# Expert stage: semaphore clears moved into the main block, and the last tiles' tensor-engine order rearranged

A Trainium2 kernel in raw Bass, reviewed for correctness before it was run.

## The reference

~~~python
import math
import jax, jax.numpy as jnp
from jax import lax
import numpy as np
D_MODEL = 1024
BATCH = 1
SEQ = 1024
DEPTH = 1
DEC_BATCH = 8
DEC_SEQ = 8
PAST_LEN = 2048
PAGE_SIZE = 128
HEAD_DIM = 64
H_DIFF = 4
H_SB = 8
DIFF_W = H_DIFF * 2 * HEAD_DIM
SB_W = H_SB * HEAD_DIM
MIX_W = DIFF_W + SB_W
N_BUCKETS = 32
MAX_DISTANCE = 128
N_GROUPS = 4
EXPERTS_PER_GROUP = 4
TOP_K_INNER = 2
D_EXPERT = 256
Q_BLOCK = 128
NORM_EPS = 1e-6
SUBLN_EPS = 1e-5
kernel_name = 'hymba_diffattn_stickbreak_hmoe_step'
def lambda_init(layer):
    return 0.8 - 0.6 * math.exp(-0.3 * layer)
def rms_norm(x, g, eps=NORM_EPS):
    xf = x.astype(jnp.float32)
    y = xf * lax.rsqrt(jnp.mean(xf * xf, axis=-1, keepdims=True) + eps)
    return (y * g.astype(jnp.float32)).astype(x.dtype)
def project(h, w_in):
    B, T, _ = h.shape
    p = h @ w_in
    qd, kd, vd, qs, ks, vs = jnp.split(
        p, [DIFF_W, 2 * DIFF_W, 3 * DIFF_W, 3 * DIFF_W + SB_W, 3 * DIFF_W + 2 * SB_W], axis=-1)
    rd = lambda a: a.reshape(B, T, H_DIFF, 2 * HEAD_DIM)
    rs = lambda a: a.reshape(B, T, H_SB, HEAD_DIM)
    return rd(qd), rd(kd), rd(vd), rs(qs), rs(ks), rs(vs)
def rel_bucket(rel):
    n = jnp.maximum(-rel, 0)
    max_exact = N_BUCKETS // 2
    nf = jnp.maximum(n, 1).astype(jnp.float32)
    large = max_exact + (jnp.log(nf / max_exact) / math.log(MAX_DISTANCE / max_exact)
                         * (N_BUCKETS - max_exact)).astype(jnp.int32)
    large = jnp.minimum(large, N_BUCKETS - 1)
    return jnp.where(n < max_exact, n, large)
def diff_attention(q, k, v, q_pos, k_pos, rel_bias, lam, subln_g, lam_init):
    B, Tq, H, _ = q.shape
    Tk = k.shape[1]
    qf = q.astype(jnp.float32).reshape(B, Tq, H, 2, HEAD_DIM)
    kf = k.astype(jnp.float32).reshape(B, Tk, H, 2, HEAD_DIM)
    s = jnp.einsum('bqhcd,bkhcd->bchqk', qf, kf) * (HEAD_DIM ** -0.5)
    bias = jnp.transpose(rel_bias.astype(jnp.float32)[rel_bucket(k_pos[None, :] - q_pos[:, None])],
                         (2, 0, 1))
    mask = k_pos[None, :] <= q_pos[:, None]
    s = jnp.where(mask, s + bias, -jnp.inf)
    p = jax.nn.softmax(s, axis=-1)
    w = p[:, 0] - lam * p[:, 1]
    o = jnp.einsum('bhqk,bkhe->bqhe', w, v.astype(jnp.float32))
    o = o * lax.rsqrt(jnp.mean(o * o, axis=-1, keepdims=True) + SUBLN_EPS)
    o = o * subln_g.astype(jnp.float32) * (1.0 - lam_init)
    return o.reshape(B, Tq, H * 2 * HEAD_DIM)
def stick_breaking_attention(q, k, v, q_pos, k_pos):
    B, Tq, H, _ = q.shape
    z = jnp.einsum('bqhd,bkhd->bhqk', q.astype(jnp.float32), k.astype(jnp.float32)) * (HEAD_DIM ** -0.5)
    mask = k_pos[None, :] < q_pos[:, None]
    log_beta = jax.nn.log_sigmoid(z)
    log_rest = jnp.where(mask, jax.nn.log_sigmoid(-z), 0.0)
    suffix = lax.cumsum(log_rest, axis=3, reverse=True) - log_rest
    a = jnp.where(mask, jnp.exp(log_beta + suffix), 0.0)
    o = jnp.einsum('bhqk,bkhd->bqhd', a, v.astype(jnp.float32))
    return o.reshape(B, Tq, H * HEAD_DIM)
def mix(qd, qs, q_pos, kd, vd, ks, vs, k_pos, rel_bias, lam, subln_g, lam_init):
    od = diff_attention(qd, kd, vd, q_pos, k_pos, rel_bias, lam, subln_g, lam_init)
    osb = stick_breaking_attention(qs, ks, vs, q_pos, k_pos)
    return jnp.concatenate([od, osb], axis=-1)
def hmoe(x, w_group, b_group, w_erouter, b_erouter, w_gate, w_up, w_down):
    B, T, D = x.shape
    xt = x.reshape(B * T, D)
    xf = xt.astype(jnp.float32)
    gl = xf @ w_group.astype(jnp.float32) + b_group.astype(jnp.float32)
    pg = jax.nn.softmax(gl, axis=-1)
    g = jnp.argmax(gl, axis=-1)
    pg_sel = jnp.take_along_axis(pg, g[:, None], axis=1)[:, 0]
    el = jnp.einsum('nd,dge->nge', xf, w_erouter.astype(jnp.float32)) + b_erouter.astype(jnp.float32)
    el_g = jnp.take_along_axis(el, g[:, None, None], axis=1)[:, 0]
    tv, ti = lax.top_k(el_g, TOP_K_INNER)
    wi = jax.nn.softmax(tv, axis=-1)
    inner = jnp.einsum('nk,nke->ne', wi, jax.nn.one_hot(ti, EXPERTS_PER_GROUP, dtype=jnp.float32))
    gates = pg_sel[:, None, None] * jax.nn.one_hot(g, N_GROUPS, dtype=jnp.float32)[:, :, None] * inner[:, None, :]
    a = jax.nn.silu(jnp.einsum('nd,gedf->ngef', xt, w_gate)) * jnp.einsum('nd,gedf->ngef', xt, w_up)
    y = jnp.einsum('ngef,gefd->nd', a * gates[..., None].astype(a.dtype), w_down)
    return y.reshape(B, T, D).astype(x.dtype)
def setup_inputs(seed: int = 0) -> dict:
    key = jax.random.key(seed)
    ks = jax.random.split(key, 24)
    n_pages = PAST_LEN // PAGE_SIZE
    n_pool = (DEC_BATCH * n_pages * 5) // 4
    nrm = lambda k, s, sc: jax.random.normal(k, s, jnp.float32) * sc
    page_table = jax.random.permutation(ks[0], n_pool)[:DEC_BATCH * n_pages].reshape(DEC_BATCH, n_pages).astype(jnp.int32)
    return {
        'x_prompt': nrm(ks[1], (BATCH, SEQ, D_MODEL), 1.0),
        'x_sample': nrm(ks[2], (DEC_BATCH, DEC_SEQ, D_MODEL), 1.0),
        'cache_kv_diff': nrm(ks[3], (n_pool, PAGE_SIZE, DEPTH, 2, H_DIFF, 2 * HEAD_DIM), 1.0),
        'cache_kv_sb': nrm(ks[4], (n_pool, PAGE_SIZE, DEPTH, 2, H_SB, HEAD_DIM), 1.0),
        'page_table': page_table,
        'rel_bias': nrm(ks[5], (N_BUCKETS, H_DIFF), 0.5),
        'g_mix': 1.0 + nrm(ks[6], (DEPTH, D_MODEL), 0.02),
        'w_in': nrm(ks[7], (DEPTH, D_MODEL, 3 * MIX_W), D_MODEL ** -0.5),
        'lambda_q1': nrm(ks[8], (DEPTH, HEAD_DIM), 0.1),
        'lambda_k1': nrm(ks[9], (DEPTH, HEAD_DIM), 0.1),
        'lambda_q2': nrm(ks[10], (DEPTH, HEAD_DIM), 0.1),
        'lambda_k2': nrm(ks[11], (DEPTH, HEAD_DIM), 0.1),
        'subln_g': 1.0 + nrm(ks[12], (DEPTH, 2 * HEAD_DIM), 0.02),
        'w_out': nrm(ks[13], (DEPTH, MIX_W, D_MODEL), MIX_W ** -0.5),
        'g_ffn': 1.0 + nrm(ks[14], (DEPTH, D_MODEL), 0.02),
        'w_group': nrm(ks[15], (DEPTH, D_MODEL, N_GROUPS), D_MODEL ** -0.5),
        'b_group': nrm(ks[16], (DEPTH, N_GROUPS), 0.01),
        'w_erouter': nrm(ks[17], (DEPTH, D_MODEL, N_GROUPS, EXPERTS_PER_GROUP), D_MODEL ** -0.5),
        'b_erouter': nrm(ks[18], (DEPTH, N_GROUPS, EXPERTS_PER_GROUP), 0.01),
        'w_gate': nrm(ks[19], (DEPTH, N_GROUPS, EXPERTS_PER_GROUP, D_MODEL, D_EXPERT), D_MODEL ** -0.5),
        'w_up': nrm(ks[20], (DEPTH, N_GROUPS, EXPERTS_PER_GROUP, D_MODEL, D_EXPERT), D_MODEL ** -0.5),
        'w_down': nrm(ks[21], (DEPTH, N_GROUPS, EXPERTS_PER_GROUP, D_EXPERT, D_MODEL), D_EXPERT ** -0.5),
        'g_final': 1.0 + nrm(ks[22], (D_MODEL,), 0.02),
    }
def reference(x_prompt, x_sample, cache_kv_diff, cache_kv_sb, page_table, rel_bias, g_mix, w_in,
              lambda_q1, lambda_k1, lambda_q2, lambda_k2, subln_g, w_out, g_ffn, w_group, b_group,
              w_erouter, b_erouter, w_gate, w_up, w_down, g_final):
    xp, xs = x_prompt, x_sample
    B, S, _ = xp.shape
    DB, T, _ = xs.shape
    P = page_table.shape[1] * cache_kv_diff.shape[1]
    nb = S // Q_BLOCK
    p_pos = jnp.arange(S)
    s_qpos = P + jnp.arange(T)
    s_kpos = jnp.arange(P + T)
    kvd_p, kvs_p, kvd_s, kvs_s = [], [], [], []
    to_blocks = lambda a: jnp.moveaxis(a.reshape(B, nb, Q_BLOCK, *a.shape[2:]), 1, 0)
    for l in range(DEPTH):
        li = lambda_init(l)
        f32 = lambda a: a.astype(jnp.float32)
        lam = (jnp.exp(jnp.sum(f32(lambda_q1[l]) * f32(lambda_k1[l])))
               - jnp.exp(jnp.sum(f32(lambda_q2[l]) * f32(lambda_k2[l]))) + li)
        h = rms_norm(xp, g_mix[l])
        qd, kd, vd, qs, ks_, vs = project(h, w_in[l])
        def one_block(args, kd=kd, vd=vd, ks_=ks_, vs=vs, lam=lam, l=l, li=li):
            qdb, qsb, pb = args
            return mix(qdb, qsb, pb, kd, vd, ks_, vs, p_pos, rel_bias, lam, subln_g[l], li)
        o = lax.map(one_block, (to_blocks(qd), to_blocks(qs), p_pos.reshape(nb, Q_BLOCK)))
        o = jnp.moveaxis(o, 0, 1).reshape(B, S, MIX_W)
        xp = xp + o.astype(xp.dtype) @ w_out[l]
        xp = xp + hmoe(rms_norm(xp, g_ffn[l]), w_group[l], b_group[l], w_erouter[l], b_erouter[l],
                       w_gate[l], w_up[l], w_down[l])
        kvd_p.append(jnp.stack([kd, vd], axis=2))
        kvs_p.append(jnp.stack([ks_, vs], axis=2))
        h = rms_norm(xs, g_mix[l])
        qd, kd, vd, qs, ks_, vs = project(h, w_in[l])
        new_d = jnp.stack([kd, vd], axis=2)
        new_s = jnp.stack([ks_, vs], axis=2)
        past_d = cache_kv_diff[:, :, l][page_table].reshape(DB, P, 2, H_DIFF, 2 * HEAD_DIM)
        past_s = cache_kv_sb[:, :, l][page_table].reshape(DB, P, 2, H_SB, HEAD_DIM)
        all_d = jnp.concatenate([past_d, new_d.astype(past_d.dtype)], axis=1)
        all_s = jnp.concatenate([past_s, new_s.astype(past_s.dtype)], axis=1)
        o = mix(qd, qs, s_qpos, all_d[:, :, 0], all_d[:, :, 1], all_s[:, :, 0], all_s[:, :, 1],
                s_kpos, rel_bias, lam, subln_g[l], li)
        xs = xs + o.astype(xs.dtype) @ w_out[l]
        xs = xs + hmoe(rms_norm(xs, g_ffn[l]), w_group[l], b_group[l], w_erouter[l], b_erouter[l],
                       w_gate[l], w_up[l], w_down[l])
        kvd_s.append(new_d)
        kvs_s.append(new_s)
    y_prompt = rms_norm(xp, g_final)
    y_sample = rms_norm(xs, g_final)
    new_kv_diff_prompt = jnp.stack(kvd_p, axis=2)
    new_kv_sb_prompt = jnp.stack(kvs_p, axis=2)
    new_kv_diff_sample = jnp.stack(kvd_s, axis=2)
    new_kv_sb_sample = jnp.stack(kvs_s, axis=2)
    return (y_prompt, y_sample, new_kv_diff_prompt, new_kv_sb_prompt, new_kv_diff_sample, new_kv_sb_sample)
_drawn_inputs = setup_inputs
def setup_inputs(seed=0):
    import zlib
    import numpy as np
    out = dict(_drawn_inputs(seed))
    spreads = {}
    factors = {'lambda_k1': 6.469,
     'lambda_q2': 6.595,
     'subln_g': 10.841,
     'b_group': 19.628,
     'b_erouter': 27.828,
     'g_final': 7.972,
     'g_ffn': 3.515}
    for name, (base, spread) in spreads.items():
        noise = np.random.default_rng([zlib.crc32(name.encode()), seed]).standard_normal(out[name].shape)
        drawn = base * np.exp(spread * noise) if base else spread * noise
        out[name] = __import__('jax').numpy.asarray(drawn.astype(out[name].dtype))
    for name, factor in factors.items():
        out[name] = (out[name] * factor).astype(out[name].dtype)
    return out
~~~

## The kernel before

This version passed the check below.

Parts that the change does not touch are left out, as marked.

~~~python
import math
from contextlib import ExitStack
import numpy as np
import concourse.bass as bass
from concourse import mybir
from concourse.alu_op_type import AluOpType as ALU
ACT = mybir.ActivationFunctionType
AX = mybir.AxisListType
F32 = mybir.dt.float32
I32 = mybir.dt.int32
F32R = mybir.dt.float32r
D_MODEL = 1024
SEQ = 1024
DEC_BATCH, DEC_SEQ = 8, 8
PAST_LEN, PAGE = 2048, 128
N_PAGES = PAST_LEN // PAGE
HEAD = 64
H_DIFF, H_SB = 4, 8
HALF_W = H_DIFF * 2 * HEAD
MIX_W = 2 * HALF_W
N_BUCKETS, MAX_DISTANCE = 32, 128
N_GROUPS, PER_GROUP = 4, 4
N_EXPERTS = N_GROUPS * PER_GROUP
TOP_K = 2
D_EXPERT = 256
NORM_EPS, SUBLN_EPS = 1e-6, 1e-5
LAMBDA_INIT = 0.8 - 0.6 * math.exp(-0.3 * 0)
P = 128
KC = D_MODEL // P
N_SAMPLE = DEC_BATCH * DEC_SEQ
PT = SEQ // P
TILES = PT + 1
BANK = 512
BLOCKS = MIX_W // P
NEAR = 2 * P
DIST = 3 * P
NEG = -1e30
GU = 2 * D_EXPERT
FK = D_EXPERT // P
W_PLACES = 4
W_AHEAD = 2
ROW_PLACES = 3
MOE_TILES = (TOP_K * (SEQ + N_SAMPLE) + N_EXPERTS * (P - 1)) // P
# ... lines 44 to 49 left out
def constants(nc, ctx, t):
    t.ident = ctx.enter_context(nc.sbuf_tensor("ident", [P, P], F32))
    t.ones = ctx.enter_context(nc.sbuf_tensor("ones", [P, P], F32))
    t.neg_half = ctx.enter_context(nc.sbuf_tensor("neg_half", [P, 1], F32))
    t.waits_passed = ctx.enter_context(nc.semaphore("waits_passed"))
    t.const_ready = ctx.enter_context(nc.semaphore("const_ready"))
# ... lines 56 to 69 left out
def clear_left(pool, t):
    for one in t.left:
        pool.sem_clear(one)
ROLE_NAMES = ("k", "q", "v")
ROLE_COLS = {"q": 0, "k": 1, "v": 2}
GROUPS = [(kind, role) for kind in range(2) for role in ROLE_NAMES]
CHUNKS = [(c0, c0 + BANK) for c0 in range(0, SEQ, BANK)]
BY_ROWS = len(CHUNKS)
X_PLACES = 3
PJ_BANKS = 3
# ... lines 80 to 87 left out
def project(nc, t):
    with ExitStack() as ctx:
        sems = []
        def sb(name, shape, dt=F32):
            return ctx.enter_context(nc.sbuf_tensor(name, shape, dt))
        def ps(name, shape):
            return ctx.enter_context(nc.psum_tensor(name, shape, F32))
        def sem(name):
            sems.append(t.held.enter_context(nc.semaphore(name)))
            return sems[-1]
        steps = project_steps()
        number = {step: n for n, step in enumerate(steps)}
        in_rows = {step: n for n, step in enumerate(s for s in steps if GROUPS[s[0]][1] != "q" or s[2] == BY_ROWS)}
        in_cols = {step: n for n, step in enumerate(s for s in steps if s not in in_rows)}
        of_group = [[s for s in steps if s[0] == g] for g in range(len(GROUPS))]
        turned = {step: n for n, step in enumerate(s for s in steps if GROUPS[s[0]][1] == "k" and s[1] < PT or s[2] == BY_ROWS)}
# ... lines 104 to 137 left out
        assert all(name == "page" and p < N_PAGES for name, _, p in first_uses)
        tables = Tables(nc, ctx, sems, t, [xT_ps[:, n, :] for n in range(2)], by_distance)
        def last_of(g):
            return number[of_group[g][-1]] + 1
        with nc.Block() as block:
# ... lines 143 to 352 left out
            def _(act):
                with nc.allow_non_contiguous_dma(reason="one small vector"):
                    act.dma_start(g_T[:, :], t.g_mix.rearrange("(k p) -> p k", p=P)).then_inc(g_loaded, 16)
                def high_x(m):
# ... lines 357 to 421 left out
        t.proj_stores = [(rows_stored[u], 16 * len(row_stores[u])) for u in range(3)] + \
            [(qkT_stored[u], 16 * len(range(u, len(staged), 3))) for u in range(3)]
        t.left = sems
def table_places(nc, ctx, t):
    def keep(name, shape, dt=F32):
        return ctx.enter_context(nc.sbuf_tensor(name, shape, dt))
# ... lines 428 to 433 left out
class Tables:
    def __init__(self, nc, ctx, sems, t, banks, by_distance):
        def sb(name, shape, dt=F32):
            return ctx.enter_context(nc.sbuf_tensor(name, shape, dt))
        def sem(name):
            sems.append(t.held.enter_context(nc.semaphore(name)))
            return sems[-1]
        self.t, self.banks = t, banks
        self.rb = sb("rel_bias_rows", [N_BUCKETS + 2, H_DIFF + 1])
# ... lines 443 to 448 left out
        self.lam_exp = sb("lambda_exps", [P, 2])
        self.halves = sb("map_of_halves", [P, 2])
        self.g_in = sb("subln_in", [P, 1])
        self.zeroed, self.rb_loaded, self.lam_loaded = sem("rb_zeroed"), sem("rb_loaded"), sem("lam_loaded")
# ... lines 453 to 456 left out
    def loads(self, sp):
# ... lines 458 to 464 left out
        sp.dma_start(self.g_in[:, :], t.subln_g.rearrange("(p a) -> p a", a=1)).then_inc(self.lam_loaded, 16)
        sp.dma_start(self.halves[:, :], t.half_map).then_inc(self.lam_loaded, 16)
        sp.dma_start(t.pages[:, :], t.page_table.rearrange("(a s) n -> a (s n)", a=1)).then_inc(self.pages_loaded, 16)
    def spread(self, sp):
# ... lines 469 to 508 left out
    def rest(self, dve):
# ... lines 510 to 514 left out
        dve.wait_ge(step, 5)
        dve.scalar_tensor_tensor(t.row_factor[:, :], self.halves[:, 1:2], t.neg_lambda[:, 0:1], self.halves[:, 0:1],
                                 ALU.mult, ALU.add)
        dve.tensor_scalar_mul(t.sub_g[:, :], self.g_in[:, :], 1.0 - LAMBDA_INIT)
# ... lines 519 to 523 left out
DIFF, STICK = 0, 1
TURNS = 4
PAIR = 2
KIND_BLOCKS = BLOCKS // 2
COL_TILE = 32
PLACES = 3
PER_TURN = 8
PAGE_PLACES = 17
AHEAD_PAGES = 15
LATE_PAGES = 7
FIRST_PAGES = {DIFF: 4, STICK: 3}
D_PAGES = N_PAGES + 1
KEYS = PAST_LEN + DEC_SEQ
V_GROUPS = (D_PAGES + PER_TURN - 1) // PER_TURN
NEW = N_PAGES
S_GROUPS = N_PAGES // 2 + 1
S_KEYS = 2 * PAGE
# ... lines 541 to 574 left out
STEPS = dict(s="score", m="soft", o="out", n="norm", t="turn_out", p="page", q="page_scores", k="peak", w="weigh",
             h="share", u="turn", a="apply", r="rows", f="heads", z="store", b="spread")
ORDERS = {
# ... lines 578 to 631 left out
def ring_places(plan, kind):
    chunks = score_chunks(kind)
    places, reads, total = {}, {}, [0] * PLACES
    for step in plan:
        name, _, *args = step
        if name not in ("score", "page", "page_scores", "turn", "turn_out") and not (
                name == "out" and args[1] < len(turned_groups(kind, args[0]))):
            continue
# ... lines 640 to 646 left out
def page_places(nc, ctx, t, name):
    t.page_rows = ctx.enter_context(nc.sbuf_tensor(name, [P, PAGE_PLACES, PAIR, KIND_BLOCKS, P], F32))
def head_places(nc, ctx, t):
    t.head_qT = ctx.enter_context(nc.sbuf_tensor("head_qT", [P, 2, SEQ], F32))
    t.head_kT = ctx.enter_context(nc.sbuf_tensor("head_kT", [P, 2, SEQ], F32))
    t.head_v = ctx.enter_context(nc.sbuf_tensor("head_v", [P, 2, PT, P], F32))
    t.near_stick = ctx.enter_context(nc.sbuf_tensor("near_bias_stick", [P, NEAR], F32))
    t.oT_stored = [ctx.enter_context(nc.semaphore(f"oT_stored{u}")) for u in range(2)]
    t.qk_loaded = [ctx.enter_context(nc.semaphore(f"qk_loaded{u}")) for u in range(2)]
    t.v_loaded = [ctx.enter_context(nc.semaphore(f"v_loaded{u}")) for u in range(2)]
    t.near_stick_loaded = ctx.enter_context(nc.semaphore("near_stick_loaded"))
# ... lines 658 to 661 left out
IDS = 4
# ... lines 663 to 687 left out
def attention(nc, t, kind):
    with ExitStack() as ctx:
        sems = []
        def sb(name, shape, dt=F32):
            return ctx.enter_context(nc.sbuf_tensor(f"{name}_{kind}", shape, dt))
        def ps(name, shape):
            return ctx.enter_context(nc.psum_tensor(f"{name}_{kind}", shape, F32))
        def sem(name):
            sems.append(t.held.enter_context(nc.semaphore(f"{name}_{kind}")))
            return sems[-1]
        def count(name, per):
            return Count(sem(name), per)
# ... lines 700 to 702 left out
        if kind == DIFF:
            S = sb("scores", [P, 2, 2, SEQ])
# ... lines 705 to 1292 left out
        if kind == STICK:
            sems += t.page_loaded + t.qk_loaded + t.v_loaded + t.oT_stored + [t.near_stick_loaded]
            sems += t.rows_stored + t.qkT_stored
        t.left = sems
N_LOGITS = N_GROUPS + N_EXPERTS
N_SLOTS = MOE_TILES * P
ALL = TILES * P
# ... lines 1300 to 1304 left out
Y_BANKS = 3
O_PLACES = 2
FAR_BLOCKS = BLOCKS - 2
ROUTE_COLS = COL_TILE
def mix_out(nc, t):
    with ExitStack() as ctx:
        sems = []
        def sb(name, shape, dt=F32):
            return ctx.enter_context(nc.sbuf_tensor(name, shape, dt))
        def ps(name, shape):
            return ctx.enter_context(nc.psum_tensor(name, shape, F32))
        def sem(name):
            sems.append(t.held.enter_context(nc.semaphore(name)))
            return sems[-1]
        LAST = TILES - 1
        N = DEC_BATCH * H_DIFF * DEC_SEQ
        GROUPS_OF_K = P // ROUTE_COLS
# ... lines 1322 to 1345 left out
        x_loaded = [sem(f"x_again_loaded{u}") for u in range(2)]
        x1_stored, h_stored = t.x1_stored, t.h_stored
        zero_y = sb("zero_y", [P, D_MODEL])
        zeroed, spare_stored = sem("zeroed_y"), sem("spare_rows_stored")
# ... lines 1350 to 1358 left out
        SUMMED = 1 + DEC_BATCH + 1
        COPIED = SUMMED + 2 * (BLOCKS - H_DIFF)
        SAMPLE_DONE = COPIED + 3 + H_DIFF
        EARLY = tuple(range(4))
        SPLIT_ORDER = tuple(range(len(EARLY), BLOCKS)) + EARLY
# ... lines 1364 to 1370 left out
        with nc.Block() as block:
            @block.sync
            def _(sp):
# ... lines 1374 to 1402 left out
                for n in range(TILES):
                    load_o(n + O_PLACES)
                    sp.wait_ge(x1_done, 2 * n + 2)
                    sp.dma_start(t.x1[n * P:(n + 1) * P, :], x1[:, n % 2, :]).then_inc(x1_stored[n % 2], 16)
                    load_x(n + 2)
                    sp.wait_ge(h_done, n + 1)
                    sp.dma_start(t.h2[n * P:(n + 1) * P, :], h[:, n % 2, :]).then_inc(h_stored[n % 2], 16)
                sp.wait_ge(spare_stored, 16)
            @block.tensor
# ... lines 1412 to 1484 left out
            def _(dve):
# ... lines 1486 to 1492 left out
                def residual(n, c):
                    m = 2 * n + c
                    cols = slice(c * BANK, (c + 1) * BANK)
                    if c == 0:
                        dve.wait_ge(x_loaded[n % 2], 16 * (n // 2 + 1))
                        if n >= 2:
                            dve.wait_ge(x1_stored[n % 2], 16 * (n // 2))
                            dve.wait_ge(h_done, n - 1)
                            dve.wait_ge(squares, n - 1)
# ... lines 1502 to 1510 left out
                def h_rows(n):
# ... lines 1512 to 1515 left out
                    if n >= 2:
                        dve.wait_ge(h_stored[n % 2], 16 * (n // 2))
                    by_chunk = "p (c k) -> p c k"
                    dve.scalar_tensor_tensor(h[:, n % 2, :].rearrange("p (k c) -> p c k", k=KC),
# ... lines 1520 to 1597 left out
            def _(act):
# ... lines 1599 to 1643 left out
                keep_parts(LAST)
        t.left = sems + t.w_out_loaded + t.oT_loaded
def route_constants(nc, ctx, t):
    def keep(name, shape, dt=F32):
        return ctx.enter_context(nc.sbuf_tensor(name, shape, dt, side="right"))
# ... lines 1649 to 1654 left out
    t.route_loaded = ctx.enter_context(nc.semaphore("route_loaded"))
    t.x1_stored = [ctx.enter_context(nc.semaphore(f"x1_stored{u}")) for u in range(2)]
    t.h_stored = [ctx.enter_context(nc.semaphore(f"h2_stored{u}")) for u in range(2)]
# ... lines 1658 to 1663 left out
ROUTE_CONSTANTS = 6
def expert_places(nc, ctx, t):
    def keep(name, shape, dt=F32):
        return ctx.enter_context(nc.sbuf_tensor(name, shape, dt))
# ... lines 1668 to 1680 left out
    t.x1_loaded = [ctx.enter_context(nc.semaphore(f"x1_loaded{n}")) for n in range(TILES)]
    t.g_final_loaded = ctx.enter_context(nc.semaphore("g_final_loaded"))
    t.w_ahead = [ctx.enter_context(nc.semaphore(f"expert_ahead{n}")) for n in range(W_AHEAD)]
    t.added = ctx.enter_context(nc.semaphore("expert_rows_added"))
    t.rows_loaded = [ctx.enter_context(nc.semaphore(f"slot_rows_loaded{n}")) for n in range(ROW_PLACES)]
def place_ahead(e):
    return (e + 1) % W_PLACES
def load_ahead(engine, t, e):
    n = place_ahead(e)
    for c, w in enumerate((t.w_gate, t.w_up)):
        engine.dma_start(t.w_gu[:, n, c, :, :], w[e].rearrange("(p k) n -> p k n", p=P)).then_inc(t.w_ahead[e], 16)
    engine.dma_start(t.w_dn[:, n, :, :], t.w_down[e].rearrange("(k p) n -> p k n", p=P)).then_inc(t.w_ahead[e], 16)
def gather_rows(pool, t, tile):
    pool.indirect_dma_start(t.slot_rows[:, tile % ROW_PLACES, :], None, t.h2[:, :],
                            bass.IndirectOffsetOnAxis(ap=t.slot_tok[:, tile:tile + 1], axis=0))\
        .then_inc(t.rows_loaded[tile % ROW_PLACES], 16)
def route(nc, t):
    with ExitStack() as ctx:
        sems = []
        def sb(name, shape, dt=F32):
            return ctx.enter_context(nc.sbuf_tensor(name, shape, dt))
        def sem(name):
            sems.append(t.held.enter_context(nc.semaphore(name)))
            return sems[-1]
        G, J, E = N_GROUPS, PER_GROUP, N_EXPERTS
        PAIRS = TOP_K * TILES
        LANES = P // COL_TILE
        PLACE_CHUNK = 6
# ... lines 1709 to 1711 left out
        g_hot = sb("g_hot", [P, TILES, G])
        one = sb("one_hot", [P, 2, TILES, J])
        tmp = sb("tmp4", [P, TILES, G])
        top = sb("top", [P, 4, TILES, 1])
# ... lines 1716 to 1746 left out
        cnt_ps = ctx.enter_context(nc.psum_tensor("counts_ps", [P, 2, BANK], F32))
        lane_ps = ctx.enter_context(nc.psum_tensor("token_lanes_ps", [P, BANK], F32))
        tok_ps = ctx.enter_context(nc.psum_tensor("slot_tok_ps", [P, BANK], F32))
        te_ps = ctx.enter_context(nc.psum_tensor("tile_expert_ps", [P, BANK], F32))
        gate_lane_ps = ctx.enter_context(nc.psum_tensor("gate_lanes_ps", [P, BANK], F32))
        gate_ps = ctx.enter_context(nc.psum_tensor("slot_gate_ps", [P, BANK], F32))
# ... lines 1753 to 1756 left out
        with nc.Block() as block:
            @block.vector
            def _(dve):
# ... lines 1760 to 1782 left out
                link(dve.tensor_reduce(top[:, 0, :, :], el[:, :, :], axis=AX.X, op=ALU.max))
                first_max(el[:, :, :], top[:, 0, :, :], one[:, 0, :, :])
                link(dve.scalar_tensor_tensor(el[:, :, :], one[:, 0, :, :], NEG, el[:, :, :], ALU.mult, ALU.add))
                link(dve.tensor_reduce(top[:, 1, :, :], el[:, :, :], axis=AX.X, op=ALU.max))
                first_max(el[:, :, :], top[:, 1, :, :], one[:, 1, :, :])
                link(dve.tensor_tensor(top[:, 2, :, :], top[:, 1, :, :], top[:, 0, :, :], ALU.subtract))
                t.n_wdiff = done[0]
                for k in range(TOP_K):
                    link(dve.tensor_tensor(hot[:, k, :, :, :], wide(one[:, k, :, :].unsqueeze(2), S4),
                                           wide(g_hot[:, :, :].unsqueeze(3), S4), ALU.mult))
                link(dve.memset(hot[N_SAMPLE:P, :, PT, :, :], 0.0))
# ... lines 1794 to 1825 left out
                SQ, SP_ = [P, PAIRS, MOE_TILES], [P, PLACE_CHUNK, P]
# ... lines 1827 to 1873 left out
            def _(sp):
                for u in range(2):
                    sp.wait_ge(t.x1_stored[u], 16 * len(range(u, TILES, 2)))
                    sp.wait_ge(t.h_stored[u], 16 * len(range(u, TILES, 2)))
                for e in range(W_AHEAD):
                    load_ahead(sp, t, e)
# ... lines 1880 to 1921 left out
            def _(pool):
                clear_left(pool, t)
                for u in range(2):
                    pool.wait_ge(t.h_stored[u], 16 * len(range(u, TILES, 2)))
                    pool.wait_ge(t.x1_stored[u], 16 * len(range(u, TILES, 2)))
                pool.wait_ge(step, t.n_slot_tok)
                gather_rows(pool, t, 0)
        t.left = sems + [t.route_loaded]
def load_final_inputs(engine, t):
    engine.dma_start(t.g_final_row, t.g_final.partition_broadcast(P)).then_inc(t.g_final_loaded, 16)
    for n in range(TILES):
        engine.dma_start(t.x1_rows[:, n, :], t.x1[n * P:(n + 1) * P, :]).then_inc(t.x1_loaded[n], 16)
def experts(nc, t):
    with ExitStack() as ctx:
        sems = []
        def sb(name, shape, dt=F32):
            return ctx.enter_context(nc.sbuf_tensor(name, shape, dt))
        def ps(name, shape):
            return ctx.enter_context(nc.psum_tensor(name, shape, F32))
        def sem(name):
            sems.append(t.held.enter_context(nc.semaphore(name)))
            return sems[-1]
        class TileCount:
            def __init__(self, name, per):
                self.sem, self.per = sem(name), per
            def reached(self, engine, tile, k=0):
                if tile >= 0:
                    engine.wait_ge(self.sem, tile * self.per + k + 1)
        w_gu, w_dn, rows, rows_loaded = t.w_gu, t.w_dn, t.slot_rows, t.rows_loaded
        gu_split = t.gu_split
        xT = sb("slot_rows_T", [P, 2, 2, KC, P], F32R)
        gate = sb("silu_gate", [P, 2, D_EXPERT])
        act_rows = sb("expert_act", [P, 2, D_EXPERT])
        aT = sb("expert_act_T", [P, 2, FK, P])
        y = sb("expert_out", [P, 2, D_MODEL])
        gu_ps = ps("gate_up_ps", [P, 2, GU])
        xT_ps = ps("slot_rows_T_ps", [P, 2, BANK])
        aT_ps = ps("act_T_ps", [P, BANK])
        y_ps = ps("expert_out_ps", [P, 2, BANK])
        gu_loaded = [sem(f"w_gate_up_loaded{n}") for n in range(W_PLACES)]
        dn_loaded = [sem(f"w_down_loaded{n}") for n in range(W_PLACES)]
        xT_done, xT_hi, xT_kept = TileCount("xT_in_psum", 2), TileCount("xT_hi_kept", 2), TileCount("xT_kept", 2)
        gu_hi, gu_lo = TileCount("w_gate_up_hi", 2), TileCount("w_gate_up_lo", 2)
        gu_done, silu = TileCount("gate_up_in_psum", 1), TileCount("silu_done", 1)
        a_done, aT_done = TileCount("act_done", 1), TileCount("aT_in_psum", 1)
        aT_kept = TileCount("aT_kept", 1)
        y_done = TileCount("y_in_psum", 2)
        y_kept = [TileCount("y_half0_kept", 1), TileCount("y_half1_kept", 1)]
        whole_T = y[:, 1, :].rearrange("p (k c) -> p k c", c=P)
        x, g_row = t.x1_rows, t.g_final_row
        ss = sb("sum_squares3", [P, 3, TILES])
        eps = sb("norm_eps", [P, 2])
        out_stored = sem("out_stored")
        squares, eps_ready, roots = sem("squares3_done"), sem("norm_eps_ready"), sem("roots3_done")
        rstd, normed = sem("rstd3_done"), sem("out_done")
        NORMS = ((0, 1), (1, 3), (3, 5), (5, 7), (7, TILES))
        def live(n):
            return P if n < PT else N_SAMPLE
        def place(engine, tile):
            return engine.value_load(t.tile_place[0:1, tile:tile + 1], min_val=0, max_val=W_PLACES - 1)
        PRODUCTS = ((0, 0), (1, 0), (0, 1))
        with nc.Block() as block:
            @block.sync
            def _(sp):
                for tile in range(MOE_TILES):
                    e = sp.value_load(t.tile_expert[0:1, tile:tile + 1], min_val=0, max_val=N_EXPERTS - 1)
                    load = sp.value_load(t.tile_load[0:1, tile:tile + 1], min_val=0, max_val=1)
                    at = place(sp, tile)
                    if tile < W_AHEAD:
                        sp.wait_ge(t.w_ahead[tile], 48)
                    gu_lo.reached(sp, tile - W_PLACES, 1)
                    if tile == W_PLACES:
                        gu_done.reached(sp, 0)
                    own_wait(sp, t)
                    for n, w in enumerate((t.w_gate, t.w_up)):
                        sp.dma_start(w_gu[:, bass.ds(at, 1), n, :, :].rearrange("p a k n -> p (a k) n"),
                                     w[bass.ds(e, 1), :, :].rearrange("e (p k) n -> p (e k) n", p=P),
                                     cond=load).then_inc(gu_loaded[tile % W_PLACES], 16)
                    y_done.reached(sp, tile - W_PLACES, 1)
# ... lines 2001 to 2004 left out
                wanted = sp.value_load(t.adds_wanted[0:1, 0:1], min_val=16 * N_EXPERTS, max_val=16 * MOE_TILES)
                sp.wait_ge(t.added, wanted)
                load_final_inputs(sp, t)
                for n in range(TILES):
                    sp.wait_ge(normed, n + 1)
                    sp.dma_start(t.y[n * P:n * P + live(n), :], x[0:live(n), n, :]).then_inc(out_stored, 16)
                sp.wait_ge(out_stored, 16 * TILES)
            @block.gpsimd
            def _(pool):
                for tile in range(1, ROW_PLACES):
                    gather_rows(pool, t, tile)
                pool.memset(eps[:, 0:1], NORM_EPS).then_inc(eps_ready, 1)
                clear_left(pool, t)
                def add_rows(tile):
                    for c in range(2):
                        y_kept[c].reached(pool, tile)
                    if tile:
                        pool.wait_ge(t.added, 16 * tile)
                    pool.indirect_dma_start(t.x1[:, :], bass.IndirectOffsetOnAxis(ap=t.slot_out[:, tile:tile + 1], axis=0),
                                            y[:, tile % 2, :], None, compute_op=ALU.add).then_inc(t.added, 16)
                behind = ROW_PLACES + 2
                for tile in range(ROW_PLACES, MOE_TILES + behind):
                    if tile < MOE_TILES:
                        xT_done.reached(pool, tile - ROW_PLACES, 1)
                        gather_rows(pool, t, tile)
                    if tile >= behind:
                        add_rows(tile - behind)
                pool.wait_ge(t.added, 16 * MOE_TILES)
            @block.tensor
            def _(pe):
                def turn_rows(tile):
                    pe.wait_ge(rows_loaded[tile % ROW_PLACES], 16 * (tile // ROW_PLACES) + 16)
                    for half in range(2):
                        xT_kept.reached(pe, tile - 1, half)
                        for k in range(4):
                            last = pe.transpose(xT_ps[:, half, k * P:(k + 1) * P],
                                                rows[:, tile % ROW_PLACES, (4 * half + k) * P:(4 * half + k + 1) * P],
                                                t.ident[:, :])
                        last.then_inc(xT_done.sem, 1)
                def gate_up(tile):
                    u = tile % 2
                    if tile == 0:
                        pe.wait_ge(t.w_ahead[0], 48)
                        for k in range(KC):
                            if k % 4 == 0:
                                xT_hi.reached(pe, 0, k // 4)
                            last = pe.matmul(gu_ps[:, 0, :].rearrange("p (c n) -> p c n", c=2), whole_T[:, k, :],
                                             w_gu[:, place_ahead(0), :, k, :], start=(k == 0), stop=(k == KC - 1))
                        last.then_inc(gu_done.sem, 1)
                        return
                    xT_kept.reached(pe, tile, 1)
                    a_done.reached(pe, tile - 2)
                    for k in range(KC):
                        if k % 4 == 0:
                            gu_lo.reached(pe, tile, k // 4)
                        for m, (a, b) in enumerate(PRODUCTS):
                            last = pe.matmul(gu_ps[:, u, :], xT[:, u, a, k, :], gu_split[:, u, b, k, :],
                                             start=(k == 0 and m == 0), stop=(k == KC - 1 and m == 2))
                    last.then_inc(gu_done.sem, 1)
                def turn_act(tile):
                    u = tile % 2
                    a_done.reached(pe, tile)
                    aT_kept.reached(pe, tile - 1)
                    for k in range(FK):
                        last = pe.transpose(aT_ps[:, k * P:(k + 1) * P], act_rows[:, u, k * P:(k + 1) * P], t.ident[:, :])
                    last.then_inc(aT_done.sem, 1)
                def down(tile):
                    u, at = tile % 2, place(pe, tile)
                    aT_kept.reached(pe, tile)
                    pe.wait_ge(dn_loaded[tile % W_PLACES], 16 * (tile // W_PLACES) + 16)
                    if tile < W_AHEAD:
                        pe.wait_ge(t.w_ahead[tile], 48)
                    for c in range(2):
                        y_kept[c].reached(pe, tile - 1)
                        own_wait(pe, t)
                        for k in range(FK):
                            last = pe.matmul(y_ps[:, c, :], aT[:, u, k, :],
                                             w_dn[:, bass.ds(at, 1), k, c * BANK:(c + 1) * BANK]
                                             .rearrange("p a n -> p (a n)"), start=(k == 0), stop=(k == FK - 1))
                        last.then_inc(y_done.sem, 1)
                turn_rows(0)
                for tile in range(MOE_TILES):
                    gate_up(tile)
                    if tile + 1 < MOE_TILES:
                        turn_rows(tile + 1)
                    if tile:
                        down(tile - 1)
                    turn_act(tile)
                down(MOE_TILES - 1)
            @block.vector
            def _(dve):
                def split_gu(tile):
                    raw = w_gu[:, bass.ds(place(dve, tile), 1), :, :, :].rearrange("p a c k n -> p k (a c) n")
                    for half in range(2):
                        at, u = slice(4 * half, 4 * half + 4), tile % 2
                        gu_hi.reached(dve, tile, half)
                        own_wait(dve, t)
                        dve.tensor_tensor(gu_split[:, u, 1, at, :].rearrange("p k (c n) -> p k c n", c=2), raw[:, at, :, :],
                                          gu_split[:, u, 0, at, :].bitcast(F32).rearrange("p k (c n) -> p k c n", c=2),
                                          ALU.subtract).then_inc(gu_lo.sem, 1)
                def split_rows(tile):
                    for half in range(2):
                        at, u = slice(4 * half, 4 * half + 4), tile % 2
                        xT_hi.reached(dve, tile, half)
                        dve.tensor_tensor(xT[:, u, 1, at, :], xT_ps[:, half, :].rearrange("p (k c) -> p k c", c=P),
                                          xT[:, u, 0, at, :].bitcast(F32), ALU.subtract).then_inc(xT_kept.sem, 1)
                def multiply(tile):
                    u = tile % 2
                    silu.reached(dve, tile)
                    aT_done.reached(dve, tile - 2)
                    dve.tensor_tensor(act_rows[:, u, :], gu_ps[:, u, D_EXPERT:GU], gate[:, u, :], ALU.mult)\
                       .then_inc(a_done.sem, 1)
                def keep_y(tile):
                    u = tile % 2
                    y_done.reached(dve, tile, 1)
                    if tile >= 2:
                        dve.wait_ge(t.added, 16 * (tile - 1))
                    dve.tensor_scalar_mul(y[:, u, BANK:D_MODEL], y_ps[:, 1, :], t.slot_gate[:, tile:tile + 1])\
                       .then_inc(y_kept[1].sem, 1)
# ... lines 2124 to 2133 left out
                keep_y(MOE_TILES - 1)
                dve.wait_ge(t.g_final_loaded, 16)
                for m, (n0, n1) in enumerate(NORMS):
                    dve.wait_ge(roots, m + 2)
                    dve.reciprocal(ss[:, 2, n0:n1], ss[:, 1, n0:n1]).then_inc(rstd, 1)
                    dve.wait_ge(rstd, m + 1)
                    for n in range(n0, n1):
                        dve.scalar_tensor_tensor(x[:, n, :], x[:, n, :], ss[:, 2, n:n + 1], g_row, ALU.mult, ALU.mult)\
                           .then_inc(normed, 1)
            @block.scalar
            def _(act):
                def split_gu(tile):
                    raw = w_gu[:, bass.ds(place(act, tile), 1), :, :, :].rearrange("p a c k n -> p k (a c) n")
                    act.wait_ge(gu_loaded[tile % W_PLACES], 32 * (tile // W_PLACES) + 32)
                    if tile < W_AHEAD:
                        act.wait_ge(t.w_ahead[tile], 48)
                    gu_done.reached(act, tile - 2)
                    own_wait(act, t)
# ... lines 2152 to 2175 left out
                def keep_y(tile):
                    u = tile % 2
                    y_done.reached(act, tile, 0)
                    if tile >= 2:
                        act.wait_ge(t.added, 16 * (tile - 1))
                    act.activation(y[:, u, 0:BANK], y_ps[:, 0, :], ACT.Copy, scale=t.slot_gate[:, tile:tile + 1])\
                       .then_inc(y_kept[0].sem, 1)
# ... lines 2183 to 2187 left out
                    swish(tile)
                    if tile + 1 == MOE_TILES:
                        act.wait_ge(eps_ready, 1)
                        act.activation(eps[:, 1:2], eps[:, 0:1], ACT.Sqrt).then_inc(roots, 1)
                    if tile + 1 < MOE_TILES:
                        split_rows(tile + 1)
                    keep_act(tile)
                    if tile:
                        keep_y(tile - 1)
                keep_y(MOE_TILES - 1)
                for m, (n0, n1) in enumerate(NORMS):
                    for n in range(n0, n1):
                        act.wait_ge(t.x1_loaded[n], 16)
                        if n:
                            act.wait_ge(squares, n)
                        act.activation(t.square3, x[:, n, :], ACT.Square, accum_out=ss[:, 0, n:n + 1]).then_inc(squares, 1)
                    act.wait_ge(squares, n1)
                    act.activation(ss[:, 1, n0:n1], ss[:, 0, n0:n1], ACT.Sqrt, scale=1.0 / D_MODEL, bias=eps[:, 0:1])\
                       .then_inc(roots, 1)
        with nc.Block() as block:
            @block.gpsimd
            def _(pool):
                for one in sems + t.w_ahead + t.rows_loaded + t.x1_stored + t.h_stored + t.x1_loaded + [t.g_final_loaded, t.added]:
                    pool.sem_clear(one)
def buckets_of(n):
    exact = N_BUCKETS // 2
    ratio = np.maximum(n, 1).astype(np.float32) / np.float32(exact)
    large = exact + (np.log(ratio) / np.float32(math.log(MAX_DISTANCE / exact)) * np.float32(N_BUCKETS - exact))\
        .astype(np.int32)
    return np.where(n < exact, n, np.minimum(large, N_BUCKETS - 1))
def host_constants():
    n = 2 * P - 1 - np.arange(DIST)
    table = np.zeros((N_BUCKETS + 2, DIST), np.float32)
    seen = n >= 0
    table[buckets_of(np.maximum(n, 0))[seen], np.arange(DIST)[seen]] += 1
    table[N_BUCKETS - 1, seen] -= 1
    table[N_BUCKETS, n < 0] = NEG
    table[N_BUCKETS + 1, n <= 0] = NEG
    mask_rows = np.zeros((2, H_DIFF + 1), np.float32)
    mask_rows[0, :H_DIFF] = 1
    mask_rows[1, H_DIFF] = 1
    half = np.arange(P) // DEC_SEQ % 2
    half_map = np.stack([1 - half, half], 1).astype(np.float32)
    rank = np.tile(np.arange(N_GROUPS, 0, -1, dtype=np.float32), (TILES, 1))
    spare = np.zeros((P, TILES), np.float32)
# ... lines 2233 to 2235 left out
    more = {"rank_const": rank, "spare_const": spare,
            "before_const": before, "token_const": token,
            "sum_map": np.tile(np.eye(COL_TILE, dtype=np.float32), (P // COL_TILE, 1)),
            "column_const": np.arange(P, dtype=np.float32)}
    return more | {"bucket_table": table, "mask_rows": mask_rows, "half_map": half_map, "eye": np.eye(P, dtype=np.float32)}
INPUTS = ["x", "cache_d", "cache_s", "page_table", "rel_bias", "g_mix", "w_in", "lambda_q1", "lambda_k1", "lambda_q2",
          "lambda_k2", "subln_g", "w_out", "g_ffn", "w_group", "b_group", "w_erouter", "b_erouter", "w_gate", "w_up",
          "w_down", "g_final", "eye", "bucket_table", "mask_rows", "half_map", "rank_const", "column_const", "spare_const", "before_const", "token_const", "sum_map"]
OUTPUTS = ["y", "new_kvd", "new_kvs"]
def step_kernel(nc, t):
    def scratch(name, shape, dt=F32):
        return nc.dram_tensor(name, shape, dt).ap()
# ... lines 2248 to 2256 left out
    with ExitStack() as ctx:
        constants(nc, ctx, t)
        t.logits = ctx.enter_context(nc.sbuf_tensor("logits", [P, TILES, N_LOGITS], F32))
        with ExitStack() as att:
# ... lines 2261 to 2263 left out
            t.page_loaded = [att.enter_context(nc.semaphore(f"page_loaded{n}")) for n in range(PAGE_PLACES)]
            t.rows_stored = [att.enter_context(nc.semaphore(f"rows_stored{u}")) for u in range(3)]
            t.qkT_stored = [att.enter_context(nc.semaphore(f"qkT_stored{u}")) for u in range(3)]
            stage(t, project, nc, t)
            page_places(nc, att, t, "pages")
            t.sample_o = att.enter_context(nc.sbuf_tensor("sample_o", [P, DEC_BATCH, P], F32))
            t.head_oT = att.enter_context(nc.sbuf_tensor("head_oT", [P, 2, SEQ], F32))
            t.oT_tiles = att.enter_context(nc.sbuf_tensor("oT_tiles", [P, O_PLACES, FAR_BLOCKS, P], F32))
            t.oT_loaded = [ctx.enter_context(nc.semaphore(f"oT_loaded{u}")) for u in range(O_PLACES)]
            t.w_out_raw = t.page_rows[:, 0:BLOCKS, :, :, :].rearrange("p k e b n -> p k (e b n)")
            t.w_out_loaded = [att.enter_context(nc.semaphore(f"w_out_loaded{k}")) for k in range(BLOCKS)]
# ... lines 2275 to 2281 left out
        with ExitStack() as parts:
            t.gu_split = parts.enter_context(nc.sbuf_tensor("w_gate_up_split", [P, 2, 2, KC, GU], F32R))
# ... lines 2284 to 2286 left out
def kernel(**inputs):
# ... lines 2288 to 2309 left out
    for name in INPUTS:
        arrays[f"in_{name}"] = np.ascontiguousarray(host[name])
        dram[name] = nc.dram_tensor(f"in_{name}", host[name].shape, mybir.dt.from_np(host[name].dtype),
                                    kind="ExternalInput").ap()
    for name in OUTPUTS:
        dram[name] = nc.dram_tensor(f"out_{name}", (ALL, D_MODEL), F32, kind="ExternalOutput").ap()
# ... lines 2316 to 2325 left out
~~~

## The change

The tail of the expert stage should get shorter. Semaphores that no engine waits on once the final norm has begun are cleared by gpsimd inside the main block, behind `normed`, so the closing block has fewer clears left to issue. On the tensor engine the second-to-last tile's down projection is split into its two halves around the last tile's activation transpose, so scalar can copy that transpose out of PSUM while the second half runs.

~~~diff
--- before.py
+++ after.py
@@ -1967,15 +1967,17 @@
         aT_kept = TileCount("aT_kept", 1)
         y_done = TileCount("y_in_psum", 2)
         y_kept = [TileCount("y_half0_kept", 1), TileCount("y_half1_kept", 1)]
         whole_T = y[:, 1, :].rearrange("p (k c) -> p k c", c=P)
+        used_after_norm = len(sems)
         x, g_row = t.x1_rows, t.g_final_row
         ss = sb("sum_squares3", [P, 3, TILES])
         eps = sb("norm_eps", [P, 2])
         out_stored = sem("out_stored")
         squares, eps_ready, roots = sem("squares3_done"), sem("norm_eps_ready"), sem("roots3_done")
         rstd, normed = sem("rstd3_done"), sem("out_done")
         NORMS = ((0, 1), (1, 3), (3, 5), (5, 7), (7, TILES))
+        passed_by_all = sems[0:used_after_norm] + t.w_ahead + t.x1_stored + t.h_stored + [t.g_final_loaded]
         def live(n):
             return P if n < PT else N_SAMPLE
         def place(engine, tile):
             return engine.value_load(t.tile_place[0:1, tile:tile + 1], min_val=0, max_val=W_PLACES - 1)
@@ -2029,8 +2031,11 @@
                         gather_rows(pool, t, tile)
                     if tile >= behind:
                         add_rows(tile - behind)
                 pool.wait_ge(t.added, 16 * MOE_TILES)
+                pool.wait_ge(normed, 1)
+                for one in passed_by_all:
+                    pool.sem_clear(one)
             @block.tensor
             def _(pe):
                 def turn_rows(tile):
                     pe.wait_ge(rows_loaded[tile % ROW_PLACES], 16 * (tile // ROW_PLACES) + 16)
@@ -2067,30 +2072,33 @@
                     aT_kept.reached(pe, tile - 1)
                     for k in range(FK):
                         last = pe.transpose(aT_ps[:, k * P:(k + 1) * P], act_rows[:, u, k * P:(k + 1) * P], t.ident[:, :])
                     last.then_inc(aT_done.sem, 1)
-                def down(tile):
+                def down(tile, halves=(0, 1)):
                     u, at = tile % 2, place(pe, tile)
                     aT_kept.reached(pe, tile)
                     pe.wait_ge(dn_loaded[tile % W_PLACES], 16 * (tile // W_PLACES) + 16)
                     if tile < W_AHEAD:
                         pe.wait_ge(t.w_ahead[tile], 48)
-                    for c in range(2):
+                    for c in halves:
                         y_kept[c].reached(pe, tile - 1)
                         own_wait(pe, t)
                         for k in range(FK):
                             last = pe.matmul(y_ps[:, c, :], aT[:, u, k, :],
                                              w_dn[:, bass.ds(at, 1), k, c * BANK:(c + 1) * BANK]
                                              .rearrange("p a n -> p (a n)"), start=(k == 0), stop=(k == FK - 1))
                         last.then_inc(y_done.sem, 1)
                 turn_rows(0)
-                for tile in range(MOE_TILES):
+                for tile in range(MOE_TILES - 1):
                     gate_up(tile)
-                    if tile + 1 < MOE_TILES:
-                        turn_rows(tile + 1)
+                    turn_rows(tile + 1)
                     if tile:
                         down(tile - 1)
                     turn_act(tile)
+                gate_up(MOE_TILES - 1)
+                down(MOE_TILES - 2, (0,))
+                turn_act(MOE_TILES - 1)
+                down(MOE_TILES - 2, (1,))
                 down(MOE_TILES - 1)
             @block.vector
             def _(dve):
                 def split_gu(tile):
@@ -2206,9 +2214,9 @@
                        .then_inc(roots, 1)
         with nc.Block() as block:
             @block.gpsimd
             def _(pool):
-                for one in sems + t.w_ahead + t.rows_loaded + t.x1_stored + t.h_stored + t.x1_loaded + [t.g_final_loaded, t.added]:
+                for one in [one for one in sems if one not in passed_by_all] + t.rows_loaded + t.x1_loaded + [t.added]:
                     pool.sem_clear(one)
 def buckets_of(n):
     exact = N_BUCKETS // 2
     ratio = np.maximum(n, 1).astype(np.float32) / np.float32(exact)
~~~

## The check

The check is the build for the chip, then a run in the instruction-level simulator with its race detector on. The run must end, and the outputs must be finite and agree with the reference within bounds. The ways it can end:

A. it passes
B. a data race: two accesses to the same memory (SBUF, PSUM or DRAM) that nothing orders, a PSUM bank conflict among them
C. a semaphore race: a wait that different increments can meet, or an increment or clear that is not ordered with a wait and can change what the wait sees
D. deadlock or hang: instructions wait on each other for ever, whether the build finds the cycle, the simulator stops, or the run times out
E. NaN or inf turns up in an output or on the way
F. wrong values: finite, but they differ from the reference by more than the check allows
G. a read of memory that was never written or still holds another tile's data, or an access out of bounds
H. the build refuses the kernel: no space, an operand or instruction that the hardware rules do not allow, or a check of the builder such as low-precision accumulation
I. the chip stops the program with an error

## The review, before the run

`MOE_TILES` is (2·1088 + 16·127)//128 = 32, so the rearranged tail concerns tiles 30 and 31.

**Clears inside the block.** Gpsimd clears `passed_by_all` after `pool.wait_ge(normed, 1)`. Every wait and every increment on those semaphores must come before the first `normed`.
- Vector: `normed` follows `keep_y(MOE_TILES - 1)` and the `g_final_loaded` wait in program order.
- Scalar: vector waits `roots` at 2. The first `roots` increment is the eps square root. The second comes after scalar's own `keep_y(31)`, so all its tile waits are past.
- Tensor: its last instruction makes `y_done` 64, and vector's `keep_y(31)` waits for 31·2+1+1 = 64.
- SP: its waits on `gu_lo`, `gu_done`, `y_done` and `w_ahead` precede `load_final_inputs`. That call's DMA raises `g_final_loaded`, which vector waits for.
- Gpsimd: its own `xT_done` and `y_kept` waits come earlier in its program.

**No increment still in flight.**
- Final values are consumed: `gu_lo` and `xT_kept` by `gate_up(31)`, `a_done` by `turn_act(31)`, `aT_kept` by `down(31)`, `silu` by `multiply(31)`, both `y_kept` by `add_rows(31)`.
- Each `gu_loaded` place gets 8·32 = 256, and its last tile waits 32·7+32 = 256. Each `dn_loaded` place ends at 128, which tensor waits for.
- `w_ahead` reaches 48, and SP waits for 48 on both. `g_final_loaded` has one DMA of 16.
- `x1_stored` and `h_stored` were waited to their full counts in `route`, an earlier block.

**Membership.** `used_after_norm` is taken before `out_stored`, `squares`, `eps_ready`, `roots`, `rstd` and `normed` are created, so none of those is cleared early. `rows_loaded`, `x1_loaded` and `added` stay in the closing block. The two lists together equal the old one, with nothing dropped or doubled. Nothing before `normed` waits on gpsimd's new wait, so it closes no cycle.

**Tensor order.** The old tail was `gate_up(31)`, `down(30)`, `turn_act(31)`, `down(31)`. The new one is `gate_up(31)`, `down(30, (0,))`, `turn_act(31)`, `down(30, (1,))`, `down(31)`.
- `y_done` still rises 61, 62, 63, 64 for (30,0), (30,1), (31,0), (31,1), so scalar's wait for 61 and vector's for 62 keep their meaning.
- `aT` has two places. `down(30, (1,))` reads place 0 while `keep_act(31)` fills place 1, whose last reader, `down(29)`, precedes `turn_act(31)` on tensor.
- `aT_ps` has its own bank. `turn_act(31)` waits `aT_kept` for tile 30, so the previous contents have been copied out.
- The half-0 accumulation group stops before the transposes and half 1 starts in another bank. No group is split within a bank, and the sums are unchanged.
- The repeated waits in the second `down(30, …)` call are already met. The extra `place(pe, 30)` costs one more register load, against about three per tile on SP.

**Least trusted place: a new dependency cycle.** `turn_act(31)` needs `a_done` 32 from vector's `multiply(31)`. The second half of `down(30)` now comes after it, and vector's `keep_y(30)` needs that half (`y_done` 62). If vector ran `keep_y(30)` before `multiply(31)`, the engines would wait on each other for ever.

The vector loop body is not shown. Scalar's visible order is `swish(tile)`, `split_rows(tile + 1)`, `keep_act(tile)`, then `keep_y(tile - 1)`. Vector's `multiply`, `split_rows`, `keep_y` most likely mirror it, which leaves no cycle. Scalar is safe as shown, since its `keep_y(30)` needs only 61 and follows `keep_act(31)`. `down(30, (1,))` needs `y_kept[1]` for tile 29, which vector produces in the trip for tile 30.

**Numerics, shapes, memory.** No operand, shape or dtype changes. There is no new SBUF or PSUM allocation.

Chances: A 88%, B 1%, C 4%, D 5%, E 0%, F 1%, G 0%, H 1%, I 0%.

Forecast: A

## The result

The version passed the check. It also gave the right result on a Trainium2 chip.

## An earlier try

An earlier version of this change failed with a semaphore race:

~~~text
SemaphoreRace: Pool (I-25081) drains, which waits for semaphore $133  to reach 160, the software DGE's count for the DMAs it queued on it, but the semaphore is at 0 after being decremented or cleared by Pool (I-19820) without a dma_reset: on hardware Pool is still waiting (dma_reset the semaphore before clearing it).
~~~

From that version to this one:

~~~diff
--- before.py
+++ after.py
@@ -1970,20 +1970,19 @@
         whole_T = y[:, 1, :].rearrange("p (k c) -> p k c", c=P)
         used_after_norm = len(sems)
         x, g_row = t.x1_rows, t.g_final_row
         ss = sb("sum_squares3", [P, 3, TILES])
         eps = sb("norm_eps", [P, 2])
         out_stored = sem("out_stored")
         squares, eps_ready, roots = sem("squares3_done"), sem("norm_eps_ready"), sem("roots3_done")
         rstd, normed = sem("rstd3_done"), sem("out_done")
         NORMS = ((0, 1), (1, 3), (3, 5), (5, 7), (7, TILES))
-        passed_by_all = sems[0:used_after_norm] + t.w_ahead + t.rows_loaded + t.x1_stored + t.h_stored + \
-            [t.g_final_loaded, t.added]
+        passed_by_all = sems[0:used_after_norm] + t.w_ahead + t.x1_stored + t.h_stored + [t.g_final_loaded]
         def live(n):
             return P if n < PT else N_SAMPLE
         def place(engine, tile):
             return engine.value_load(t.tile_place[0:1, tile:tile + 1], min_val=0, max_val=W_PLACES - 1)
         PRODUCTS = ((0, 0), (1, 0), (0, 1))
         with nc.Block() as block:
             @block.sync
             def _(sp):
                 for tile in range(MOE_TILES):
@@ -2210,19 +2209,19 @@
                         if n:
                             act.wait_ge(squares, n)
                         act.activation(t.square3, x[:, n, :], ACT.Square, accum_out=ss[:, 0, n:n + 1]).then_inc(squares, 1)
                     act.wait_ge(squares, n1)
                     act.activation(ss[:, 1, n0:n1], ss[:, 0, n0:n1], ACT.Sqrt, scale=1.0 / D_MODEL, bias=eps[:, 0:1])\
                        .then_inc(roots, 1)
         with nc.Block() as block:
             @block.gpsimd
             def _(pool):
-                for one in [one for one in sems if one not in passed_by_all] + t.x1_loaded:
+                for one in [one for one in sems if one not in passed_by_all] + t.rows_loaded + t.x1_loaded + [t.added]:
                     pool.sem_clear(one)
 def buckets_of(n):
     exact = N_BUCKETS // 2
     ratio = np.maximum(n, 1).astype(np.float32) / np.float32(exact)
     large = exact + (np.log(ratio) / np.float32(math.log(MAX_DISTANCE / exact)) * np.float32(N_BUCKETS - exact))\
         .astype(np.int32)
     return np.where(n < exact, n, np.minimum(large, N_BUCKETS - 1))
 def host_constants():
     n = 2 * P - 1 - np.arange(DIST)
~~~

## Which parts matter

Each of these was run through the same check:

- the change without its part at lines 2093 to 2210 (from `down(MOE_TILES - 1)`) of the kernel before: deadlocked ("DeadlockException: Deadlock detected! / simulate(): machine quiescent with 5 timeline(s) still parked — deadlock: /   core 0 I-19447: parked on SemWait { wait: SyncWait { sync_type: semaphore, id: 184, ant_name: Some("out_done"), wait_mode: sem_ge_imm, wait_value: Some(1), wait_reg: None }, receive_overhead_ns: 0 }")

## Why

**Clears behind `normed`.** Gpsimd issues `for one in passed_by_all: pool.sem_clear(one)` only after `pool.wait_ge(normed, 1)`. Vector raises `normed` after `keep_y(MOE_TILES - 1)`, `dve.wait_ge(t.g_final_loaded, 16)` and `dve.wait_ge(roots, m + 2)`.

With 32 tiles, vector's last `keep_y` needs `y_done` at 64, which is tensor's last increment, so tensor's waits are past. `roots` at 2 comes after scalar's own `keep_y(31)`. SP's waits on the cleared set precede `load_final_inputs`, whose DMA raises `g_final_loaded`.

`x1_stored` and `h_stored` reached their full counts under waits in `route`. Without the `normed` wait, gpsimd could clear `g_final_loaded` after its DMA had landed but before vector's wait met it, and vector would stay there (not run).

**What stays out of the list.** `used_after_norm = len(sems)` is taken before `out_stored`, `squares`, `eps_ready`, `roots`, `rstd` and `normed` exist, so these keep their values. Taken below the line that creates `normed`, it would have cleared `normed` under SP's later waits (not run). `x1_loaded` must stay because scalar waits on it for later row tiles.

`rows_loaded` and `added` stay for another reason, which the earlier try decides. There they were cleared in the main block, behind the same `normed` wait as far as shown, and the check refused it. Pool "drains, which waits for semaphore $133 to reach 160, the software DGE's count for the DMAs it queued on it", and found 0.

`gather_rows` queues 32 gathers over three places: 11, 11 and 10, hence 176, 176 and 160. The value 160 fits `rows_loaded[2]`; `added` ends at 512. Tensor had already waited on every gather, so ordering against program waits was complete. Pool's own drain was the reader left over. Clearing these semaphores in the closing block, as before the change, passes.

**Tensor order.** The loop now makes 31 trips, and the added lines supply tile 31. `y_done` still rises 61, 62, 63, 64 in the order (30,0), (30,1), (31,0), (31,1). `aT` has two places, so the late `down(MOE_TILES - 2, (1,))` reads place 0 while tile 31 uses place 1. `aT_ps` and the two halves of `y_ps` are in separate banks, and each accumulation group is closed before the next instruction kind.

**The run with a part left out.** The part at lines 2093 to 2210 holds the four peeled calls and the closing list. Without it, tensor's program has no `gate_up(31)`, `down(30)` or `turn_act(31)`. After 31 trips it stands at `down(31)`, which needs `aT_kept` at 32 while only tiles 0 to 30 were turned.

`y_done` stops at 60. In vector's program `keep_y(31)`, needing 64, stands before the first `normed`. The printed waiter wants `out_done`, the name of `normed`, at 1. Gpsimd's own wait for that stands after `add_rows(30)`, which can never get its `y_kept`, so the waiter is SP at its first output row. This is a missing producer, not a cycle.

**The possible cycle.** On tensor, `turn_act(31)` stands before `down(30, (1,))`. If vector had `keep_y(30)` before `multiply(31)`, vector would wait for `y_done` 62 and tensor for `a_done` 32. The passing run shows that this does not happen.

**Not settled.** Vector's loop is left out, so its order is known only from the run ending. No run tested the peeled order apart from the loop bound, or the closing list alone. The match of $133 to `rows_loaded[2]` rests on the count, and where that drain stands in the program is not printed. The message names one semaphore alone; that `added` would be refused in the same way is an inference, and no run cleared it early by itself.

## On a chip

A simulator pass leaves open whether timing on hardware exposes an increment or a drain that the model orders differently; here a Trainium2 run gave the right result, as stated in the result. Nothing shown says how many chip runs were made or how their timing varied.

## The review in hindsight

The forecast was right. The deciding step was to trace each engine's last wait to the first `normed`, with counts: `y_done` at 64, `roots` at 2, `g_final_loaded` at 16. The count of 61 to 64 for the reordered tail also holds. The cycle it trusted least was stated correctly, and left open only because vector's loop is not printed.

There is one gap. The review's rule was "Every wait and every increment on those semaphores must come before the first `normed`". By that rule alone `rows_loaded` could have been cleared early too, since tensor waits for every gather; for `added`, gpsimd's own wait at 512 comes earlier in its program than the clears.

The review noted only that "`rows_loaded`, `x1_loaded` and `added` stay in the closing block", and gave no reason. The earlier try shows that the rule is incomplete: the Pool queue's own drain still counts on semaphores of software-generated DMAs. What sets the two apart is in the code, since both are raised by `pool.indirect_dma_start`, while the DMA semaphores in `passed_by_all` whose loads are printed are raised from SP.

## What to carry to other kernels

When a semaphore clear moves earlier, check the last wait and the last increment on every engine. Then check which queue raised it: a semaphore counted by DMAs issued from gpsimd still has Pool's drain as a reader, and the simulator refuses a clear before that drain without a `dma_reset`. When the last trip of a loop is peeled off, count the producers in the shortened loop and the peeled lines together, because a missing trip can show up as a deadlock reported on a distant semaphore, as it did here.
